# A change to a kernel

A Trainium2 kernel in raw Bass. Each change is traced through the code before it is run; then its result is given, and at the end why.

## The inputs

From the reference program:

~~~python
D_MODEL = 1024
BATCH = 1
SEQ = 128
DEPTH = 2
DEC_BATCH = 1
DEC_SEQ = 256
PAST_LEN = 128
GRID_W = 64
HEAD_DIM = 64
NA_HEADS = 4
NA_WIN_H = 8
NA_WIN_W = 16
MLA_HEADS = 6
MLA_Q_RANK = 256
MLA_KV_RANK = 128
MLA_NOPE_DIM = 64
MLA_ROPE_DIM = 32
MLA_V_DIM = 64
MLA_QK_DIM = MLA_NOPE_DIM + MLA_ROPE_DIM
SWA_HEADS = 6
SWA_KV_HEADS = 2
SWA_WINDOW = 128
ROPE_BASE = 10000.0
Q_BLOCK = 128
N_EXPERTS = 16
N_EXPERT_GROUPS = 4
EXPERTS_PER_GROUP = N_EXPERTS // N_EXPERT_GROUPS
TOP_K = 2
D_EXPERT = 512
RMS_EPS = 1e-6
N_MOD = 6
NA_IN = 3 * NA_HEADS * HEAD_DIM
MLA_IN = MLA_Q_RANK + MLA_KV_RANK + MLA_ROPE_DIM
SWA_IN = (SWA_HEADS + 2 * SWA_KV_HEADS) * HEAD_DIM
IN_WIDTH = NA_IN + MLA_IN + SWA_IN
MIX_WIDTH = NA_HEADS * HEAD_DIM + MLA_HEADS * MLA_V_DIM + SWA_HEADS * HEAD_DIM
kernel_name = "hybrid_prefix_flow_trunk_step"
~~~

The reference program's inputs, by name, type and shape:

~~~text
x_prompt: float32 [1, 128, 1024]
x_sample: float32 [1, 256, 1024]
c: float32 [1, 1024]
cache_na_k: float32 [1, 2, 128, 4, 64]
cache_na_v: float32 [1, 2, 128, 4, 64]
cache_mla_ckv: float32 [1, 2, 128, 128]
cache_mla_kpe: float32 [1, 2, 128, 32]
cache_swa_k: float32 [1, 2, 128, 2, 64]
cache_swa_v: float32 [1, 2, 128, 2, 64]
c_ctx: float32 [1024]
w_ada: float32 [2, 1024, 6144]
b_ada: float32 [2, 6144]
g_attn: float32 [2, 1024]
w_in: float32 [2, 1024, 1824]
g_mla_q: float32 [2, 256]
w_mla_qb: float32 [2, 256, 576]
g_mla_kv: float32 [2, 128]
w_mla_kvb: float32 [2, 128, 768]
na_rpb: float32 [2, 4, 15, 31]
swa_sink: float32 [2, 6]
w_out: float32 [2, 1024, 1024]
g_ffn: float32 [2, 1024]
w_router: float32 [1024, 16]
b_router: float32 [16]
w_gate: float32 [2, 16, 1024, 512]
w_up: float32 [2, 16, 1024, 512]
w_down: float32 [2, 16, 512, 1024]
g_final: float32 [1024]
~~~

## The kernel

This version passes the check below. Parts that the changes do not touch are left out, as marked.

~~~python
from contextlib import ExitStack
import numpy as np
import concourse.bass as bass
from concourse import mybir
F32 = mybir.dt.float32
F32R = mybir.dt.float32r
BF16 = mybir.dt.bfloat16
I32 = mybir.dt.int32
ALU = mybir.AluOpType
ACT = mybir.ActivationFunctionType
AX = mybir.AxisListType
P = 128
D = 1024
KT = D // P
DEPTH = 2
TP = 128
TS = 256
T = TP + TS
NT = T // P
TK = T + 128
GW = 64
GR = TS // GW
HD = 64
NAH, NWH, NWW = 4, 8, 16
MH, QR, KR, ND, RD, VD = 6, 256, 128, 64, 32, 64
QKD = ND + RD
SH, SKV = 6, 2
SWIN = 128
NE, NG, EPG, TOPK = 16, 4, 4, 2
DE = 512
EPS = 1e-6
# ... lines 32 to 37 left out
BIG = 2048.0
TW = 2 * GW
DRS = 2 * GR - 1
# ... lines 41 to 43 left out
PASSES = NT
MOE_CH = 3 * NE
# ... lines 46 to 49 left out
ADA_ALL = ADA_FIRST + ADA_ATT + ADA_ROUTE[0] + ADA_BETWEEN + ADA_ROUTE[1]
# ... lines 51 to 53 left out
STREAM = [[("in", i) for i in IN_ORDER] + [("out", i) for i in range(N_OUT)] for _ in range(DEPTH)]
# ... lines 55 to 57 left out
MOE_AT = [len(x) for x in STREAM]
LAYER_AT = [0, MOE_AT[0] + MOE_CH]
assert all((a + b) % SLOTS == 0 for a, b in zip(MOE_AT, LAYER_AT)) and LAYER_AT[1] % SLOTS == 0
PARTS = {("in", 2): 2, ("in", 3): 6, ("out", 0): 3, ("out", 1): 3}
# ... lines 62 to 69 stand in the diff
KEPT_W = CONST_W - 2 * TS
def constants():
    c = np.zeros((P, CONST_W), np.float32)
    def put(name, v, rows=slice(0, P)):
        a, w = CONST[name]
        c[rows, a:a + w] = v
    i = np.arange(P)
# ... lines 77 to 86 stand in the diff
    put("rotm", r, slice(0, QKD))
    put("iota", i[None, :] + 1)
    t = np.arange(TS)
    row, col = (t // GW).astype(np.float32), (t % GW).astype(np.float32)
    def angles(rot):
        per = rot // 2
        inv = (np.float32(10000.0) ** (-np.arange(0, per, 2, dtype=np.float32) / np.float32(per))).astype(np.float32)
        return np.concatenate([row[:, None] * inv, col[:, None] * inv], axis=-1).astype(np.float32)
    a = angles(HD)
    cs, sn = np.cos(a).T, np.sin(a).T
    put("cos", np.concatenate([cs, cs, cs, cs]))
    put("sin", np.concatenate([-sn, sn, -sn, sn]))
    a = angles(RD)
    cs, sn = np.cos(a).T, np.sin(a).T
    put("cosm", np.concatenate([cs, cs]), slice(ND, QKD))
    put("sinm", np.concatenate([-sn, sn]), slice(ND, QKD))
    q = np.arange(GW)
    start = np.clip(q - NWW // 2, 0, GW - NWW)
    ok = (q[None, :] >= start[:, None]) & (q[None, :] < start[:, None] + NWW)
    put("colmask", np.where(np.concatenate([ok, ok]), 0.0, NEG))
    qp = np.arange(P)
    kp = np.arange(TS)
    put("swamask", np.concatenate([np.where(np.abs(kp[None, :] - (qt * P + qp[:, None])) <= SWIN, 0.0, NEG)
# ... lines 110 to 116 stand in the diff
    return [rows[0]] + [j for pair in zip(rows[1:] + [None], turned) for j in pair if j]
def ada_in_step(i):
    if i % 2 or i // 2 > len(ADA_ATT):
        return []
# ... lines 121 to 125 left out
def job_order():
# ... lines 127 to 149 left out
    at, signalled, busy, where = 0, [0] * NB, [None] * NB, {}
    for j in order:
# ... lines 152 to 156 left out
        before = {busy[k] for k in taken if busy[k] is not None}
# ... lines 158 to 179 left out
    return (PIECES + KT) * l + PIECES * which
def roots_before(l, which):
    return 4 * l + 3 * which
def build(nc, A, C_dram, O):
# ... lines 184 to 193 stand in the diff
        cst = sb("cst", [P, KEPT_W])
        zT = sb("zT", [P, KT, T])
        hT = sb("hT", [P, KT, T])
        vT = sb("vT", [P, 2, P])
        modT = sb("modT", [P, DEPTH, 48, 2])
        gain = sb("gain", [P, 2, KT, 2])
# ... lines 200 to 206 stand in the diff
        st = sb("st", [P, 4, 6, 2])
        nsink = sb("nsink", [P, DEPTH, 3, 2])
        wr = sb("wr", [P, KT, NE])
# ... lines 210 to 223 stand in the diff
                at[0] = base
# ... lines 225 to 231 stand in the diff
        vecs = c3(carve(2 * P), 2)
        swaf = carve(2 * TS)
        qna = c3(carve(2 * T, 0), 2)
        kna = c3(carve(2 * TK), 2)
        vna = c3(carve(4 * NAH * HD), 4)
        kpeT = carve(TK)
        mq = c3(carve(MH * T), MH)
        mk_at = at[0]
        mk = c3(carve(MH * TK), MH)
        mv = c3(carve(4 * MH * VD), 4)
        swq = c3(carve(3 * T), 3)
        swk = carve(TK)
        swv = c3(carve(4 * SKV * HD), 4)
# ... lines 245 to 254 left out
        csk = carve(SKV * HD)
        ckp = carve(QKD)
        sqm = c3(carve(3 * T), 3)
        cq = c3(carve(2 * T, pr_at), 2)
        ropet = c3(carve(2 * TS), 2)
        ckvT = carve(TK)
        bpad = carve(TW)
        swq_sw, swk_sw = hT[:, 3:6, 0:TS], arow[:, 0:TS]
        rows_o = hT[:, 6:8, :].rearrange("p a b -> p (a b)")[:, 0:4 * P + RD]
        grow = c3(carve(2 * D, 0), 2)
        xs_hi, xs_lo = (c3(carve(D, src=work_r), KT) for _ in range(2))
        ysb = c3(carve(2 * D), 2)
        sa = carve(DE)
# ... lines 268 to 277 stand in the diff
        assert at[0] <= 6 * D
        hrow = [grow[:, 0, :], grow[:, 1, :], carve(D, 6 * D)]
        rlog = carve(T)
        yl = carve(2 * NT * D, yl_at).rearrange("p (t k d) -> p t k d", t=NT, k=2)
        def cv(name):
            a, w = CONST[name]
            return cst[:, a:a + w]
        ident, ones = cv("ident"), cv("ones")
        hscr = nc.dram_tensor("hscr", [T, D], F32, kind="Internal").ap()
        yscr = nc.dram_tensor("yscr", [TOPK * T, D], F32, kind="Internal").ap()
        bscr = nc.dram_tensor("bscr", [DEPTH * NAH * DRS, GW * TW], F32, kind="Internal").ap()
        bmscr = nc.dram_tensor("bmscr", [P, DEPTH, 2 * NAH * TS], F32, kind="Internal").ap()
        every_bank = ctx.enter_context(nc.psum_tensor("bank", [P, 8, 512], F32))
        banks = [every_bank[:, b, :] for b in range(8)]
# ... lines 292 to 294 left out
        bS = (bA, bG, bU, bY[0])
# ... lines 296 to 335 left out
        s_rexp = sem("s_rexp")
        s_mask = sem("s_mask")
        s_counted = sem("s_counted")
        s_cnt = sem("s_cnt")
# ... lines 340 to 345 stand in the diff
        s_xt = sem("s_xt")
        s_xh = sem("s_xh")
        s_xs = sem("s_xs")
        s_hi = sem("s_hi")
        s_lo = sem("s_lo")
        s_hu = sem("s_hu")
        s_gd = sem("s_gd")
        s_gu = sem("s_gu")
        s_sg = sem("s_sg")
        s_a = sem("s_a")
        s_at = sem("s_at")
# ... lines 357 to 364 left out
        s_gf = {(l, p): [sem(f"s_g_{l}{p}{i}") for i in range(2)] for l in range(DEPTH) for p in range(1, PASSES)}
        s_scf = {(l, p): [sem(f"s_sc_{l}{p}{i}") for i in range(2)] for l in range(DEPTH) for p in range(1, PASSES)}
# ... lines 367 to 384 left out
        def filled(j, ins):
            ins.then_inc(s_fill[JOB[j][0]], 1)
# ... lines 387 to 391 left out
        def evac(j, ins):
            ins.then_inc(s_evac[JOB[j][0]], 1)
        def read_out(eng, j):
            eng.wait_ge(s_evac[JOB[j][0]], JOB[j][1] + 1)
        class Chain:
            def __init__(self, eng, s):
                self.eng, self.s, self.n = eng, s, 0
            def __call__(self, ins):
                self.n += 1
                ins.then_inc(self.s, 1)
# ... lines 402 to 430 left out
        def chunk_no(l, p, e, kind):
            first = MOE_CH * (PASSES * l + p)
# ... lines 433 to 451 left out
        def _(sp):
# ... lines 453 to 462 left out
            for t in range(NT):
                src = A["x_prompt"][0] if t == 0 else A["x_sample"][0, (t - 1) * P:t * P, :]
                sp.dma_start(xrows[:, t, :], src).then_inc(s_x[t], 16)
            def chunk(l, k, parts):
# ... lines 467 to 473 left out
                for dst, src in parts(ring[slot][:]):
                    sp.dma_start(dst, src).then_inc(s_land[slot], 16)
# ... lines 476 to 506 left out
            for l in range(DEPTH):
# ... lines 508 to 515 left out
                def load(l, p, slot, use, w, e):
                    src = w[l, e] if isinstance(e, int) else w[l, bass.ds(e, 1)].rearrange("a p n -> (a p) n")
                    sp.dma_start(ring[slot][:], src).then_inc(moe_land(l, p, slot, 0)[0], 16)
                def stream(p):
                    n = PASSES * l + p
                    def before(slot):
# ... lines 522 to 529 left out
                    def step(i, u):
                        e = 2 * i + 1 + u
                        for kind, (w, s, back) in enumerate(((wg_d, s_gd, 1), (wu_d, s_gu, 1), (wd_d, s_y, 2))):
# ... lines 533 to 535 left out
                            elif isinstance(i, int) and i == 0:
                                sp.wait_ge((s_gd, s_gu)[slot], n * NE + 1)
# ... lines 538 to 546 left out
                    sp.wait_ge(s_gd, n * NE + NE - 1)
# ... lines 548 to 553 left out
                def skip_streams(p, many):
                    for s in s_land2:
                        wait(sp, s, 16 * (MOE_CH // SLOTS) * ((PASSES - 1) * l + p - 1))
                        for _ in range(many):
                            sp.sem_inc(s, 16 * MOE_CH // SLOTS)
# ... lines 559 to 568 left out
        def _(pe):
            mm = nc.tensor.matmul
# ... lines 571 to 615 left out
            for l in range(DEPTH):
                def ada(j, l=l):
                    kind, x, c = j[0], int(j[1]), int(j[2:])
                    if kind == "A":
                        w = arrived(pe, l, ("ada", x, c)).rearrange("p (k n) -> p k n", k=KT)
                        b = fill_begin((l, j))
                        for k in range(KT):
                            last = mm(b[32 * (k % 4):32 * (k % 4) + 32, :], sil32[:, k, :], w[:, k, :], start=(k < 4), stop=(k >= 4),
                                      skip_group_check=True)
# ... lines 625 to 726 left out
                def scores(i):
# ... lines 728 to 745 left out
                    if t > 0 and g == "swa":
                        for s in range(2):
                            last = mm(b[:, s, 0:TS], identb[:], swab[:, (t - 1) * TS:t * TS], start=False, stop=True,
                                      skip_group_check=True)
# ... lines 750 to 799 left out
                for k in range(KT):
                    h_ready(l, 1, k)
                    last = mm(b[32 * (k % 4):32 * (k % 4) + 32, 0:T], wr32[:, k, :], hT[:, k, :], start=(k < 4), stop=(k >= 4),
                              skip_group_check=True)
# ... lines 804 to 807 left out
                for t in range(NT):
                    last = turn_(b[:, t * P:(t + 1) * P], rlog[:, t * P:(t + 1) * P], ident)
                filled((l, "routerT"), last)
                for i in range(1, 2 * NT):
                    t, h = divmod(i, 2)
                    turn4((l, f"hr{t}{h}"), lambda k: hT[:, 4 * h + k, t * P:(t + 1) * P])
# ... lines 814 to 828 stand in the diff
                for bk in range(NB):
# ... lines 830 to 843 stand in the diff
                        for k in range(KT):
                            last = turn_(bX[k // 4][:, (k % 4) * P:(k % 4 + 1) * P], grow[:, par, k::KT], ident)
                        last.then_inc(s_xt, 1)
                    def product(outs, x_hi, x_lo, slot, m, done):
# ... lines 848 to 850 left out
                        for half, b in enumerate(outs):
                            for k in range(nk):
                                mm(b[:], x_hi[:, k, :], hi[:, k, half, :], start=(k == 0), stop=False)
                                last = mm(b[:], x_lo[:, k, :], hi[:, k, half, :], start=False, stop=False)
                        last.then_inc(s_hu, 1)
                        pe.wait_ge(s_lo, m + 1)
# ... lines 857 to 860 left out
                    def gate_up(e, slots):
                        pe.wait_ge(s_xs, n * NE + e + 1)
                        wait(pe, s_a, n * NE + e)
                        product([bG], xs_hi, xs_lo, slots[0], chunk_no(l, p, e, 0), s_gd)
                        product([bU], xs_hi, xs_lo, slots[1], chunk_no(l, p, e, 1), s_gu)
# ... lines 866 to 869 left out
                    def turn_a(e):
                        pe.wait_ge(s_a, n * NE + e + 1)
                        for k in range(4):
                            last = turn_(bA[:, k * P:(k + 1) * P], sa[:, k::4], ident)
# ... lines 874 to 883 stand in the diff
                        gate_up(e, [place(u, kind)[0] for kind in range(2)])
                        if not last:
                            tokens(e + 1, u, (g0 if u == 0 else g1) + 16 * i + 32)
                        down(e - 1, place(u, 2)[0])
# ... lines 888 to 893 left out
                    step(NE // 2 - 1, 0, last=True)
                    down(NE - 1, SLOTS - 1)
                experts(0)
                pe.wait_ge(s_cnt, l + 1)
# ... lines 898 to 904 stand in the diff
                done = PASSES * (l + 1)
                pe.wait_ge(s_xs, done * NE)
                pe.wait_ge(s_as, done * NE)
# ... lines 908 to 934 left out
        def _(act):
            A_ = nc.scalar.activation
            act.wait_ge(s_silx, 1)
            A_(sil[:, 1, :], sil[:, 0, :], ACT.Exp, scale=-1.0).then_inc(s_silx, 1)
            def copy(j, dst, n, rows=slice(0, P), scale=1.0):
                b = take(act, j)
                src = b[rows, 0:n]
                if len(dst.shape) == 3:
                    src = src.rearrange("p (a b) -> p a b", a=dst.shape[1])
# ... lines 944 to 966 left out
            def ada_row(l, j):
                if j[0] == "A":
                    before = ADA_ALL.index((int(j[1]), int(j[2:]))) - 1
# ... lines 970 to 973 left out
            for l in range(DEPTH):
# ... lines 975 to 1024 left out
                def exps(i):
# ... lines 1026 to 1041 left out
                    for s in range(2):
                        ins = A_(pr[(2 * i + s) % 6][:, 0:n], b[:, s], ACT.Exp, bias=st[:, r, 0, s:s + 1],
# ... lines 1044 to 1072 left out
                A_(rw[:, 0, :], rw[:, 0, :], ACT.Exp, scale=-1.0).then_inc(s_rexp, 1)
# ... lines 1074 to 1080 left out
                def experts(p):
                    n = PASSES * l + p
                    def upper(e, kind, slot, i=0, use=0):
# ... lines 1084 to 1086 left out
                        if not (isinstance(e, int) and e == 0):
                            act.wait_ge(s_hu, m - 1)
                            act.wait_ge(s_lo, m - 1)
                        A_(w_hi[:, slot % 2, :], ring[slot][:], ACT.Copy).then_inc(s_hi, 1)
                    def tokens_upper(e):
                        act.wait_ge(s_xt, n * NE + e + 1)
                        wait(act, s_gu, n * NE + e)
                        A_(xs_hi[:, 0:4, :], bX[0][:].rearrange("p (k s) -> p k s", k=4), ACT.Copy)
                        A_(xs_hi[:, 4:8, :], bX[1][:].rearrange("p (k s) -> p k s", k=4), ACT.Copy).then_inc(s_xh, 1)
                    def silu(e):
                        act.wait_ge(s_gd, n * NE + e + 1)
                        wait(act, s_at, n * NE + e)
                        A_(sa, bG[:], ACT.Silu).then_inc(s_sg, 1)
                    def turned_upper(e):
                        act.wait_ge(s_at, n * NE + e + 1)
                        wait(act, s_y, n * NE + e)
                        A_(aT_hi, bA[:].rearrange("p (k s) -> p k s", k=4), ACT.Copy).then_inc(s_ah, 1)
                    def rows_out(e, par, stored):
# ... lines 1105 to 1107 left out
                        A_(ysb[:, par, 512:1024], bY[1][:], ACT.Copy).then_inc(s_ys, 1)
# ... lines 1109 to 1142 left out
                def skip_experts(p, many):
                    act.wait_ge(s_ys, NE * (PASSES * l + p))
# ... lines 1145 to 1149 left out
                act.wait_ge(s_further, (PASSES - 1) * (l + 1))
                for t in range(NT):
                    act.dma_start(yl[:, t], yscr.rearrange("(k t p) d -> t p k d", k=TOPK, p=P)[t]).then_inc(s_yl[t], 16)
# ... lines 1153 to 1157 left out
        @block.vector
        def _(v):
            tt, ts, stt, tc = (nc.vector.tensor_tensor, nc.vector.tensor_scalar, nc.vector.scalar_tensor_tensor,
                               nc.vector.tensor_copy)
# ... lines 1162 to 1167 stand in the diff
                b = take(v, name)
                evac(name, tc(vT[:, i, 0:n], b[:, 0:n]))
            read_out(v, "vecB")
            tc(sil[:, 0, :], vT[:, 1, 0:16]).then_inc(s_silx, 1)
            v.wait_ge(s_silx, 2)
            chain(ts(sil[:, 2, :], sil[:, 1, :], 1.0, None, ALU.add))
            chain(nc.vector.reciprocal(sil[:, 1, :], sil[:, 2, :]))
            nc.vector.memset(sil32[:, :, 2:32], 0.0)
            tt(sil32[:, :, 0:2].rearrange("p k c -> p c k"), sil[:, 0, :].rearrange("p (c k) -> p c k", c=2),
               sil[:, 1, :].rearrange("p (c k) -> p c k", c=2), ALU.mult).then_inc(s_sil, 1)
            for t in range(NT):
                b = take(v, f"x{t}0")
                evac(f"x{t}0", tc(zT[:, 0:4, t * P:(t + 1) * P], b[:].rearrange("p (a b) -> p a b", a=4)))
            read_out(v, "x20")
            read_out(v, "x21")
            def rsqrt(j, nfeat):
# ... lines 1184 to 1188 left out
                x, y, t1, t2, xh = ns[:, 0, :], ns[:, 1, :], ns[:, 2, :], ns[:, 3, :], ns[:, 5, :]
                ins = ts(x, b[:, 0:NT], 1.0 / nfeat, EPS, ALU.mult, ALU.add)
# ... lines 1191 to 1198 left out
                for i in range(3):
                    chain(tt(t1, y, y, ALU.mult))
                    chain(tt(t2, t1, xh, ALU.mult))
                    ins = stt(y, t2, 1.5, y, ALU.add, ALU.mult)
                    if i < 2:
                        chain(ins)
                ins.then_inc(s_root, 1)
# ... lines 1206 to 1220 left out
            def normalise(j, l, which):
                b = take(v, j)
                def modulate(k):
                    for cond in range(2):
                        x = hT[:, k, sel(cond)]
                        ins = ts(x, x, gain[:, which, k, cond:cond + 1], modT[:, l, 24 * which + k, cond:cond + 1],
                                 ALU.mult, ALU.add)
                    ins.then_inc(s_hv, 1)
                for k in range(KT):
                    ins = tt(hT[:, k, :], zT[:, k, :], b[:, 0:T], ALU.mult)
# ... lines 1231 to 1233 left out
                    elif k % 2 == 0:
                        ins.then_inc(s_xn, 1)
# ... lines 1236 to 1239 left out
            def normalise_last(j):
                b = take(v, j)
                for k in range(KT):
                    ins = stt(hT[:, k, :], zT[:, k, :], vT[:, 1, 16 + k:17 + k], b[:, 0:T], ALU.mult, ALU.mult)
                    if k == KT // 2 - 1:
                        ins.then_inc(s_hv, 1)
                evac(j, ins)
            for l in range(DEPTH):
# ... lines 1248 to 1256 left out
                for i in range(2):
                    b = take(v, (l, f"cq{i}"))
                    ins = tc(cq[:, i, :], b[:, 0:T])
# ... lines 1260 to 1263 left out
                tt(sqm[:, 0:2, :], cq, cq, ALU.mult).then_inc(s_sqm, 1)
# ... lines 1265 to 1267 left out
                tt(sqm[:, 2, :], ckvT[:, 0:T], ckvT[:, 0:T], ALU.mult).then_inc(s_sqm, 1)
# ... lines 1269 to 1273 left out
                for i in range(2):
                    ins = stt(cq[:, i, :], cq[:, i, :], vT[:, 1, 24 + 2 * l + i:25 + 2 * l + i], b[:, 0:T], ALU.mult, ALU.mult)
# ... lines 1276 to 1289 left out
                sw, mla = ("cos", "sin"), ("cosm", "sinm")
# ... lines 1291 to 1299 left out
                rope((l, "rkp"), kpeT[mr, TP:T], lambda b: b[mr, 0:TS], mla, mr, ropet[mr, 1, :]).then_inc(s_kr, 1)
# ... lines 1301 to 1311 left out
                def top(i):
# ... lines 1313 to 1316 left out
                    if pair < 2 and t > 0:
                        v.wait_ge(s_bm, 16 * (l + 1))
                        first = (t - 1) * NAH + 2 * pair
                        chain(tt(b[:, :, 0:TS], b[:, :, 0:TS], bm[:, first:first + 2, :], ALU.add))
                    ins = nc.vector.tensor_reduce(st[:, r, 0, :], b, AX.X, ALU.max, negate=True)
                    if pair >= 5:
                        chain(ins)
                        chain(tt(st[:, r, 0, :], st[:, r, 0, :], nsink[:, l, pair - 5, :], ALU.min))
                        ins = tt(st[:, r, 2, :], st[:, r, 0, :], nsink[:, l, pair - 5, :], ALU.subtract)
                    ins.then_inc(s_max, 1)
                def norm(i):
# ... lines 1328 to 1337 left out
                    for s in range(2):
                        x = pr[(2 * i + s) % 6][:, 0:n]
                        ts(x, x, st[:, r, 4, s:s + 1], None, ALU.mult).then_inc(s_nrm, 1)
# ... lines 1341 to 1355 left out
                def add_squares(n):
# ... lines 1357 to 1359 left out
                    tt(sq_sum, sq_sum, sq_new[n % 2], ALU.add).then_inc(s_sqadd, 1)
                for n in range(KT):
                    b = take(v, (l, f"op{n}"))
                    for cond in range(2):
                        x = zT[:, n, sel(cond)]
                        ins = stt(x, b[:, sel(cond)], modT[:, l, 16 + n, cond:cond + 1], x, ALU.mult, ALU.add)
# ... lines 1366 to 1376 left out
                R = [rw[:, i, :] for i in range(12)]
                def g4(x):
                    return x.rearrange("p (g e) -> p g e", e=EPG)
                def te(x):
                    return x.rearrange("p (t e) -> p t e", t=NT)
                def spread4(x, which):
                    y = g4(x)
                    return (y.unsqueeze(2) if which == "i" else y.unsqueeze(3)).to_broadcast([P, y.shape[1], EPG, EPG])
                before = cv("before").rearrange("p (j i) -> p j i", j=EPG)
# ... lines 1386 to 1395 left out
                evac((l, "routerT"), nc.vector.tensor_reduce(
                    te(R[0]), b[:, 0:T].rearrange("p (t g r) -> p t r g", t=NT, g=4)[:, :, 0:NE, :], AX.X, ALU.add))
                v.wait_ge(s_rexp, l + 1)
                chain(ts(R[1], R[0], 1.0, None, ALU.add))
                chain(nc.vector.reciprocal(R[2], R[1]))
                chain(tt(te(R[3]), te(R[2]), brt[:].unsqueeze(1).to_broadcast([P, NT, NE]), ALU.add))
                beaten(R[3], R[5], NT * NG)
                chain(ts(R[5], R[5], TOPK - 0.5, None, ALU.is_lt))
                chain(tt(R[6], R[3], R[5], ALU.mult))
# ... lines 1405 to 1457 stand in the diff
                        tt(ring_r[slot][:], ring[slot][:], w_hi[:, slot % 2, :].bitcast(F32), ALU.subtract).then_inc(s_lo, 1)
                    def tokens_rest(e):
                        v.wait_ge(s_xh, n * NE + e + 1)
                        for h in range(2):
                            ins = tt(xs_lo[:, 4 * h:4 * h + 4, :], bX[h][:].rearrange("p (k s) -> p k s", k=4),
                                     xs_hi[:, 4 * h:4 * h + 4, :].bitcast(F32), ALU.subtract)
                        ins.then_inc(s_xs, 1)
                    def activate(e, par):
                        tc(gcol[:, par:par + 1], gsl[:, e:e + 1] if isinstance(e, int) else gsl[:, bass.ds(e, 1)]).then_inc(s_gcol, 1)
                        v.wait_ge(s_gcol, n * NE + e + 1)
                        v.wait_ge(s_gu, n * NE + e + 1)
                        v.wait_ge(s_sg, n * NE + e + 1)
                        stt(sa, bU[:], gcol[:, par:par + 1], sa, ALU.mult, ALU.mult).then_inc(s_a, 1)
# ... lines 1471 to 1484 stand in the diff
                    rest(1, 0, place(0, 0)[0])
                    turned_rest(0)
                    rest(1, 1, place(0, 1)[0])
# ... lines 1488 to 1505 left out
                experts(0)
                v.wait_ge(s_cnt, l + 1)
                most = v.value_load(cnti[0:1, 0:1], min_val=0, max_val=T)
# ... lines 1509 to 1515 stand in the diff
                def add_rows(t):
                    v.wait_ge(s_yl[t], 16 * (l + 1))
                    tt(yl[:, t, 0, :], yl[:, t, 0, :], yl[:, t, 1, :], ALU.add).then_inc(s_ysum, 1)
# ... lines 1519 to 1521 left out
                for t in range(NT):
                    cond = 1 if t == 0 else 0
                    for h in range(2):
# ... lines 1525 to 1529 left out
                        for k in range(4):
                            x = zT[:, 4 * h + k, t * P:(t + 1) * P]
                            ins = stt(x, b[:, k * P:(k + 1) * P], modT[:, l, 40 + 4 * h + k, cond:cond + 1], x, ALU.mult, ALU.add)
# ... lines 1533 to 1540 left out
        def _(g):
# ... lines 1542 to 1545 left out
            for l in range(DEPTH):
                g.dma_start(sinks[:, l, :], A["swa_sink"][l:l + 1, :].to_broadcast([P, SH])).then_inc(s_bs, 16)
            g.dma_start(brt[:], A["b_router"].rearrange("(o e) -> o e", o=1).to_broadcast([P, NE])).then_inc(s_bs, 16)
# ... lines 1549 to 1553 left out
            def masked_bias(l):
                for qr in range(GR):
                    for h in range(NAH):
                        src = bass.AP(bscr.tensor, ((l * NAH + h) * DRS + GR - 1 - qr) * GW * TW + GW - 1,
                                      [[TW - 1, GW], [GW * TW, GR], [1, GW]])
                        dst = bm_made[GW * (qr % 2):GW * (qr % 2 + 1), NAH * (qr // 2) + h, :]
                        g.dma_start(dst.rearrange("p (r c) -> p r c", r=GR), src).then_inc(s_bmd, 16)
                g.wait_ge(s_bmd, 16 * GR * NAH * (l + 1))
                b3 = bm_made.rearrange("p h (r c) -> p (h r) c", c=GW)
                nc.gpsimd.tensor_tensor(b3, b3, cv("colmask").unsqueeze(1).to_broadcast([P, 2 * NAH * GR, GW]), ALU.add)\
# ... lines 1564 to 1567 left out
            for l in range(DEPTH):
# ... lines 1569 to 1572 left out
                for dst, src in ((cnk, A["cache_na_k"][0, l].rearrange("t h d -> t (h d)")), (cck, A["cache_mla_ckv"][0, l]),
# ... lines 1574 to 1576 left out
                    g.dma_start(dst, src).then_inc(s_cache, 16)
# ... lines 1578 to 1588 left out
                nc.gpsimd.tensor_copy(mk[ND:QKD, :, :], kpeT[ND:QKD, :].unsqueeze(1).to_broadcast([RD, MH, TK])).then_inc(s_kpr, 1)
                read_out(g, (l, "rows2"))
                for name, src in (("new_na_k", rows_o[:, 0:2 * P]), ("new_mla_ckv", rows_o[:, 2 * P:3 * P]),
# ... lines 1592 to 1596 left out
                    g.dma_start(dst, src).then_inc(s_store, 16)
                g.wait_ge(s_bs, 16 * 4)
                g.wait_ge(s_o, 8 * (l + 1))
                nc.gpsimd.memset(wr32[:, :, NE:32], 0.0).then_inc(s_wr, 1)
                nc.gpsimd.tensor_copy(wr32[:, :, 0:NE], wr[:]).then_inc(s_wr, 1)
# ... lines 1602 to 1604 left out
                def experts(p):
                    n = PASSES * l + p
                    for e in range(-2, NE + 2):
                        if e + 2 < NE:
# ... lines 1609 to 1620 stand in the diff
                most = g.value_load(cnti[0:1, 0:1], min_val=0, max_val=T)
                def experts_and_scatters(p):
                    experts(p)
                    for k in range(2):
# ... lines 1625 to 1631 left out
OUTS = [("y_prompt", (1, TP, D)), ("y_sample", (1, TS, D)), ("new_na_k", (1, DEPTH, TP, NAH, HD)),
# ... lines 1633 to 1651 left out
~~~

## The check

Each version is built for the chip and then run in the instruction-level simulator with its race detector on. The run must end, and the outputs must be finite and agree with the reference within bounds. A version can fail by a data race, a semaphore race, a deadlock, NaN or inf, wrong values, a read of memory that it has not written, or a refusal by the build. The simulator fills memory that was never written with NaN and refuses most reads of bytes that still belong to an earlier tile.

## Change 1, to the kernel above

~~~diff
--- before.py
+++ after.py
@@ -62,8 +62,8 @@
 NB = 6
 CONST = {}
 _at = 0
-for _n, _w in (("ident", P), ("ones", P), ("tri", P), ("rot", P), ("rotm", QKD), ("iota", P), ("cos", TS), ("sin", TS),
-               ("cosm", TS), ("sinm", TS), ("colmask", GW), ("before", 16), ("tokid", NT), ("swamask", 2 * TS)):
+for _n, _w in (("ident", P), ("ones", P), ("tri", P), ("rotm", QKD), ("iota", P), ("cos", TS), ("sin", TS),
+               ("cosm", TS), ("sinm", TS), ("colmask", GW), ("before", 16), ("tokid", 2 * NT), ("swamask", 2 * TS)):
     CONST[_n] = (_at, _w)
     _at += _w
 CONST_W = _at
@@ -77,10 +77,6 @@
     put("ident", np.eye(P))
     put("ones", 1.0)
     put("tri", (i[:, None] < i[None, :]))
-    sw = (i // HD) * HD + (i % HD + HD // 2) % HD
-    r = np.zeros((P, P))
-    r[sw, i] = 1
-    put("rot", r)
     r = np.zeros((QKD, QKD))
     j = np.arange(RD)
     r[ND + (j + RD // 2) % RD, ND + j] = 1
@@ -110,7 +106,7 @@
                                    for qt in range(2)], axis=1))
     e = np.arange(EPG)
     put("before", np.tile((e[None, :] < e[:, None]).astype(np.float32).reshape(1, 16), (P, 1)))
-    put("tokid", i[:, None] + P * np.arange(NT)[None, :] - BIG)
+    put("tokid", np.stack(np.broadcast_arrays(i[:, None], P * np.arange(NT)[None, :] - BIG), axis=-1).reshape(P, 2 * NT))
     return c
 def ada_jobs(chunks):
     rows, turned = [f"A{x}{c}" for x, c in chunks], [f"B{x}{c}" for x, c in chunks]
@@ -184,10 +180,14 @@
     with ExitStack() as ctx:
         def sb(name, shape, dt=F32):
             return ctx.enter_context(nc.sbuf_tensor(name, shape, dt))
-        def both(name, shape):
+        def both(name, shape, halves=False):
             with ExitStack() as first:
                 plain = first.enter_context(nc.sbuf_tensor(name, shape, F32))
-            return plain, sb(name + "_r", shape, F32R)
+            if not halves:
+                return plain, sb(name + "_r", shape, F32R)
+            with ExitStack() as first:
+                rounded = first.enter_context(nc.sbuf_tensor(name + "_r", shape, F32R))
+            return plain, rounded, sb(name + "_h", shape[:-1] + [2 * shape[-1]], BF16)
         def sem(name):
             return ctx.enter_context(nc.semaphore(name))
         ring, ring_r = zip(*(both(f"ring{i}", [P, CW]) for i in range(SLOTS)))
@@ -200,7 +200,7 @@
         sil = sb("sil", [P, 3, 16])
         sil32 = sb("sil32", [P, KT, 32])
         arow = sb("arow", [P, 512])
-        identb = sb("identb", [P, P], BF16)
+        identb, onesb, trib, iotab = (sb(name, [P, P], BF16) for name in ("identb", "onesb", "trib", "iotab"))
         swab = sb("swab", [P, 2 * TS], BF16)
         sinks = sb("sinks", [P, DEPTH, SH])
         ns = sb("ns", [P, 6, NT])
@@ -210,14 +210,14 @@
         brt = sb("brt", [P, NE])
         cnt = sb("cnt", [P, 4])
         cnti = sb("cnti", [P, 2], I32)
-        idxg = sb("idxg", [P, NE], I32)
-        idxs = sb("idxs", [P, NE], I32)
+        idx = sb("idx", [P, NE, 2], I32)
+        slotf = sb("slotf", [P, NG, EPG, 2])
         gsl = sb("gsl", [P, NE])
         gcol = sb("gcol", [P, 2])
         wqb = sb("wqb", [P, 2, MH * QKD])
         wkvb = sb("wkvb", [P, MH * (ND + VD)])
         WORK = 16384
-        work, work_r = both("work", [P, WORK])
+        work, work_r, work_h = both("work", [P, WORK], halves=True)
         at = [0]
         def carve(n, base=None, src=work):
             if base is not None:
@@ -225,7 +225,7 @@
             a = at[0]
             at[0] += n
             assert at[0] <= WORK, at[0]
-            return src[:, a:a + n]
+            return src[:, 2 * a:2 * at[0]] if src is work_h else src[:, a:a + n]
         def c3(v, a):
             return v.rearrange("p (a b) -> p a b", a=a)
         xrows = c3(carve(NT * D, 0), NT)
@@ -268,10 +268,11 @@
         aT_hi, aT_lo = (c3(carve(DE, src=work_r), 4) for _ in range(2))
         yl_at = at[0]
         w_hi = c3(carve(2 * CW, src=work_r), 2)
-        vals = carve(NT * NE * 4, src=work_r).rearrange("p (t e c) -> p t e c", t=NT, e=NE)
+        vals = carve(NT * NE * 7 // 2, src=work_h).rearrange("p (t e c) -> p t e c", t=NT, e=NE)
+        maskh, rankh = (carve(NT * NE // 2, src=work_h) for _ in range(2))
         rank = carve(NT * NE)
-        wr32 = c3(carve(KT * 32), KT)
-        onehot = carve(2 * NT * EPG * P, 2 * D, work_r).rearrange("p (b t e s) -> p b t e s", b=2, t=NT, e=EPG)
+        wr32 = c3(carve(KT * 32, 2 * D), KT)
+        onehot = carve(NG * NT * EPG * P // 2, 2 * D, work_h).rearrange("p (b t e s) -> p b t e s", b=NG, t=NT, e=EPG)
         rw = c3(carve(12 * 48), 12)
         cmp1 = carve(192).rearrange("p (g j i) -> p g j i", j=4, i=4)
         cmp2 = carve(192).rearrange("p (g j i) -> p g j i", j=4, i=4)
@@ -340,6 +341,9 @@
         s_oneh = sem("s_oneh")
         s_slotp = sem("s_slotp")
         s_slot = sem("s_slot")
+        s_wts = sem("s_wts")
+        s_slotw = sem("s_slotw")
+        s_gsl = sem("s_gsl")
         s_gcol = sem("s_gcol")
         s_rest = sem("s_rest")
         s_g = [sem(f"s_g{i}") for i in range(2)]
@@ -814,15 +818,15 @@
                 for j in route[3:5]:
                     ada(j)
                 pe.wait_ge(s_mask, l + 1)
-                m = rw[:, 4, :].rearrange("p (t e) -> p t e", t=NT)
+                m = maskh.rearrange("p (t e) -> p t e", t=NT)
                 b = fill_begin((l, "rank"))
                 for t in range(NT):
                     for t2 in range(t):
-                        mm(b[:, t * NE:(t + 1) * NE], ones, m[:, t2, :], start=(t2 == 0), stop=False)
-                    last = mm(b[:, t * NE:(t + 1) * NE], cv("tri"), m[:, t, :], start=(t == 0), stop=True)
+                        mm(b[:, t * NE:(t + 1) * NE], onesb[:], m[:, t2, :], start=(t2 == 0), stop=False)
+                    last = mm(b[:, t * NE:(t + 1) * NE], trib[:], m[:, t, :], start=(t == 0), stop=True)
                 filled((l, "rank"), last)
                 for t in range(NT):
-                    last = mm(banks[7][:, 0:NE], ones, m[:, t, :], start=(t == 0), stop=(t == NT - 1))
+                    last = mm(banks[7][:, 0:NE], onesb[:], m[:, t, :], start=(t == 0), stop=(t == NT - 1))
                 last.then_inc(s_counted, 1)
                 for j in route[5:]:
                     ada(j)
@@ -830,14 +834,21 @@
                     pe.wait_ge(s_evac[bk], sum(JOB[j][0] == bk for j in LIST[:LIST.index((l, "y00") if l else (1, BETWEEN[0]))]))
                 def experts(p):
                     n = PASSES * l + p
+                    def by_slot(q, at_, what, n_):
+                        for t in range(NT):
+                            for e in range(EPG):
+                                c = at_ + e * n_
+                                last = mm(bS[q][:, c:c + n_], onehot[:, q, t, e, :], vals[:, t, q * EPG + e, what:what + n_],
+                                          start=(t == 0 and e == 0), stop=(t == NT - 1), skip_group_check=True)
+                        return last
                     for q in range(NG):
                         pe.wait_ge(s_oneh, n * NG + q + 1)
-                        for t in range(NT):
-                            for e in range(EPG):
-                                c = e * 4
-                                last = mm(bS[q][:, c:c + 4], onehot[:, q % 2, t, e, :], vals[:, t, q * EPG + e, :],
-                                          start=(t == 0 and e == 0), stop=(t == NT - 1), skip_group_check=True)
-                        last.then_inc(s_slotp, 1)
+                        by_slot(q, 0, 0, 4).then_inc(s_slotp, 1)
+                    pe.wait_ge(s_wts, l + 1)
+                    for q in range(NG):
+                        pe.wait_ge(s_slot, n * NG + q + 1)
+                        last = by_slot(q, 16, 4, 3)
+                    last.then_inc(s_slotw, 1)
                     def tokens(e, par, land):
                         pe.wait_ge(gathers(l, p)[0][par], land)
                         wait(pe, s_xs, n * NE + e)
@@ -874,10 +885,9 @@
                         last.then_inc(s_at, 1)
                     g0, g1 = gathers(l, p)[1]
                     tokens(0, 0, g0 + 16)
-                    pe.wait_ge(s_slot, NG * n + 3)
+                    pe.wait_ge(s_gsl, n + 1)
                     gate_up(0, (0, 1))
                     tokens(1, 1, g1 + 16)
-                    pe.wait_ge(s_slot, NG * (n + 1))
                     turn_a(0)
                     def step(i, u, last=False):
                         e = 2 * i + 1 + u
@@ -898,7 +908,7 @@
                 most = pe.value_load(cnti[0:1, 0:1], min_val=0, max_val=T)
                 def skip_experts(p, many):
                     pe.wait_ge(s_y, NE * (PASSES * l + p))
-                    for s, k in ((s_slotp, NG), (s_xt, NE), (s_hu, MOE_CH), (s_gd, NE), (s_gu, NE), (s_at, NE),
+                    for s, k in ((s_slotp, NG), (s_slotw, 1), (s_xt, NE), (s_hu, MOE_CH), (s_gd, NE), (s_gu, NE), (s_at, NE),
                                  (s_y, NE)):
                         pe.sem_inc(s, many * k)
                 further_passes(pe, most, experts, skip_experts)
@@ -1162,6 +1172,9 @@
             chain = Chain(v, s_chainv)
             v.wait_ge(s_const, 16)
             tc(identb[:], ident)
+            tc(onesb[:], ones)
+            tc(trib[:], cv("tri"))
+            tc(iotab[:], cv("iota"))
             v.wait_ge(s_swaf, 16)
             tc(swab[:], swaf)
             for name, i, n in (("vecA", 0, P), ("vecB", 1, 30)):
@@ -1405,53 +1418,65 @@
                 chain(nc.vector.tensor_reduce(R[7][:, 0:NT * NG], g4(R[6]), AX.X, ALU.add))
                 beaten(R[7][:, 0:NT * NG], R[8][:, 0:NT * NG], NT)
                 chain(ts(R[8][:, 0:NT * NG], R[8][:, 0:NT * NG], 0.5, None, ALU.is_lt))
-                tt(g4(R[4]), g4(R[5]), R[8][:, 0:NT * NG].unsqueeze(2).to_broadcast([P, NT * NG, EPG]), ALU.mult)\
+                tid = cv("tokid").rearrange("p (t c) -> p t c", c=2)
+                tc(vals[:, :, :, 0:2], tid.unsqueeze(2).to_broadcast([P, NT, NE, 2]))
+                tc(vals[:, :, :, 2], tid[:, :, 0:1].to_broadcast([P, NT, NE]))
+                tt(g4(maskh), g4(R[5]), R[8][:, 0:NT * NG].unsqueeze(2).to_broadcast([P, NT * NG, EPG]), ALU.mult)\
                     .then_inc(s_mask, 1)
                 for j in route[3:5]:
                     ada(l, j)
                 v.wait_ge(s_mask, l + 1)
-                chain(tt(R[6], R[2], R[4], ALU.mult))
-                chain(nc.vector.tensor_reduce(R[9][:, 0:NT], te(R[6]), AX.X, ALU.add))
-                chain(nc.vector.reciprocal(R[9][:, 4:4 + NT], R[9][:, 0:NT]))
-                chain(tt(te(R[6]), te(R[6]), R[9][:, 4:4 + NT].unsqueeze(2).to_broadcast([P, NT, NE]), ALU.mult))
-                chain(tc(vals[:, :, :, 2], te(R[6])))
-                tt(vals[:, :, :, 3], te(R[6]), vals[:, :, :, 2].bitcast(F32), ALU.subtract)
-                chain(tt(cmp1, spread4(R[4], "i"), before.unsqueeze(1).to_broadcast([P, NT * NG, EPG, EPG]), ALU.mult))
+                chain(tt(cmp1, spread4(maskh, "i"), before.unsqueeze(1).to_broadcast([P, NT * NG, EPG, EPG]), ALU.mult))
                 chain(nc.vector.tensor_reduce(g4(R[10]), cmp1, AX.X, ALU.add))
-                chain(ts(R[10], R[10], float(T), None, ALU.mult))
-                tid = cv("tokid").unsqueeze(2).to_broadcast([P, NT, NE])
-                tc(vals[:, :, :, 0], tid)
-                chain(tt(vals[:, :, :, 1], te(R[10]), tid, ALU.add))
+                chain(stt(vals[:, :, :, 3], te(R[10]), float(T), tid[:, :, 1:2].to_broadcast([P, NT, NE]), ALU.mult, ALU.add))
                 b = take(v, (l, "rank"))
-                evac((l, "rank"), stt(rank, b[:, 0:NT * NE], 1.0, R[4], ALU.add, ALU.mult))
+                stt(rankh, b[:, 0:NT * NE], 1.0, maskh, ALU.add, ALU.mult)
+                evac((l, "rank"), stt(rank, b[:, 0:NT * NE], 1.0, maskh, ALU.add, ALU.mult))
                 for j in route[5:]:
                     ada(l, j)
                 read_out(v, (l, "rank"))
+                def weights():
+                    chain(tt(R[6], R[2], maskh, ALU.mult))
+                    chain(nc.vector.tensor_reduce(R[9][:, 0:NT], te(R[6]), AX.X, ALU.add))
+                    chain(nc.vector.reciprocal(R[9][:, 4:4 + NT], R[9][:, 0:NT]))
+                    chain(tt(te(R[6]), te(R[6]), R[9][:, 4:4 + NT].unsqueeze(2).to_broadcast([P, NT, NE]), ALU.mult))
+                    chain(tc(vals[:, :, :, 4], te(R[6])))
+                    chain(tt(te(R[7]), te(R[6]), vals[:, :, :, 4], ALU.subtract))
+                    chain(tc(vals[:, :, :, 5], te(R[7])))
+                    tt(vals[:, :, :, 6], te(R[7]), vals[:, :, :, 5], ALU.subtract).then_inc(s_wts, 1)
                 def experts(p):
                     n = PASSES * l + p
                     if p:
                         ts(rank, rank, -float(P), None, ALU.add).then_inc(s_rest, 1)
                         v.wait_ge(s_rest, (PASSES - 1) * l + p)
+                        chain(tc(rankh, rank))
                         v.wait_ge(s_y, n * NE)
                         for k in range(2):
                             v.wait_ge(gathers(l, p - 1)[0][k], gathers(l, p - 1)[1][k] + G_PASS[k])
                             v.wait_ge(scatters(l, p - 1)[0][k], scatters(l, p - 1)[1] + SC_PASS)
-                    rk = te(rank)
+                    rk = te(rankh)
                     def slots(q):
                         v.wait_ge(s_slotp, NG * n + q + 1)
-                        sl = bS[q][:, 0:4 * EPG].rearrange("p (e c) -> p e c", c=4)
-                        c = slice(EPG * q, EPG * (q + 1))
-                        ts(idxg[:, c], sl[:, :, 0], BIG, None, ALU.add)
-                        ts(idxs[:, c], sl[:, :, 1], BIG, None, ALU.add)
-                        nc.vector.tensor_reduce(gsl[:, c], sl[:, :, 2:4], AX.X, ALU.add).then_inc(s_slot, 1)
+                        pairs = bS[q][:, 0:4 * EPG].rearrange("p (e c b) -> p e c b", e=EPG, c=2)
+                        chain(nc.vector.tensor_reduce(slotf[:, q], pairs, AX.X, ALU.add))
+                        ts(idx[:, EPG * q:EPG * (q + 1), :], slotf[:, q], BIG, None, ALU.add).then_inc(s_slot, 1)
+                    def gate_weights():
+                        v.wait_ge(s_slotw, n + 1)
+                        for q in range(NG):
+                            sl = bS[q][:, 16:16 + 3 * EPG].rearrange("p (e c) -> p e c", c=3)
+                            ins = nc.vector.tensor_reduce(gsl[:, EPG * q:EPG * (q + 1)], sl, AX.X, ALU.add)
+                        ins.then_inc(s_gsl, 1)
                     for q in range(NG):
                         if q >= 2:
                             slots(q - 2)
                         for t in range(NT):
-                            ins = tt(onehot[:, q % 2, t], cv("iota").unsqueeze(1).to_broadcast([P, EPG, P]),
+                            ins = tt(onehot[:, q, t], iotab[:].unsqueeze(1).to_broadcast([P, EPG, P]),
                                      rk[:, t, q * EPG:(q + 1) * EPG].unsqueeze(2).to_broadcast([P, EPG, P]), ALU.is_equal)
                         ins.then_inc(s_oneh, 1)
                     slots(NG - 2)
+                    slots(NG - 1)
+                    if p == 0:
+                        weights()
                     def rest(e, kind, slot):
                         m = chunk_no(l, p, e, kind)
                         v.wait_ge(s_hi, m + 1)
@@ -1471,14 +1496,14 @@
                     def turned_rest(e):
                         v.wait_ge(s_ah, n * NE + e + 1)
                         tt(aT_lo, bA[:].rearrange("p (k s) -> p k s", k=4), aT_hi.bitcast(F32), ALU.subtract).then_inc(s_as, 1)
+                    gate_weights()
                     rest(0, 0, 0)
-                    slots(NG - 1)
                     tokens_rest(0)
                     if p == 0:
                         v.wait_ge(s_counted, l + 1)
                         chain(nc.vector.tensor_reduce(cnt[:, 0:1], banks[7][:, 0:NE], AX.X, ALU.max))
                         tc(cnti[:, 0:1], cnt[:, 0:1]).then_inc(s_cnt, 1)
-                    v.wait_ge(s_slot, NG * (n + 1))
+                    v.wait_ge(s_gsl, n + 1)
                     rest(0, 1, 1)
                     activate(0, 0)
                     tokens_rest(1)
@@ -1509,7 +1534,7 @@
                 def skip_experts(p, many):
                     v.wait_ge(s_lo, MOE_CH * (PASSES * l + p))
                     v.wait_ge(s_as, NE * (PASSES * l + p))
-                    for s, k in ((s_rest, 1), (s_oneh, NG), (s_slot, NG), (s_gcol, NE), (s_xs, NE), (s_lo, MOE_CH),
+                    for s, k in ((s_rest, 1), (s_oneh, NG), (s_slot, NG), (s_gsl, 1), (s_gcol, NE), (s_xs, NE), (s_lo, MOE_CH),
                                  (s_a, NE), (s_as, NE)):
                         v.sem_inc(s, many * k)
                 further_passes(v, most, experts, skip_experts)
@@ -1609,12 +1634,12 @@
                             g.wait_ge(s_slot, NG * n + min((e + 2) // EPG, NG - 1) + 1)
                             wait(g, s_xt, n * NE + max(e + 1, 0))
                             g.indirect_dma_start(grow[:, e % 2, :], None, hscr,
-                                                 bass.IndirectOffsetOnAxis(ap=idxg[:, e + 2:e + 3], axis=0),
+                                                 bass.IndirectOffsetOnAxis(ap=idx[:, e + 2, 0:1], axis=0),
                                                  bounds_check=bound_h, oob_is_err=False).then_inc(gathers(l, p)[0][e % 2], 16)
                         if e < 2:
                             continue
                         g.wait_ge(s_ys, n * NE + e - 1)
-                        g.indirect_dma_start(yscr, bass.IndirectOffsetOnAxis(ap=idxs[:, e - 2:e - 1], axis=0), ysb[:, e % 2, :], None,
+                        g.indirect_dma_start(yscr, bass.IndirectOffsetOnAxis(ap=idx[:, e - 2, 1:2], axis=0), ysb[:, e % 2, :], None,
                                              bounds_check=bound_y, oob_is_err=False).then_inc(scatters(l, p)[0][e % 2], 16)
                 experts(0)
                 g.wait_ge(s_cnt, l + 1)
~~~

### Trace

1. Hunks in order.
 - CONST drops `rot` and widens `tokid` to `2 * NT`.
 - `both` gains a BF16 alias, `work_h`.
 - New BF16 tiles `onesb`, `trib`, `iotab`. `idxg`/`idxs` become `idx` [P,16,2], and `slotf` is new.
 - `vals` becomes 7 BF16 columns; `maskh` and `rankh` are new. `wr32` moves to word 2048, and `onehot` gets four BF16 buffers.
 - New semaphores `s_wts`, `s_slotw`, `s_gsl`.
 - PE: rank matmuls in BF16, then slot matmuls in two rounds, columns 0:16 and 16:28 of `bS[q]`.
 - Vector: `vals` fill, `weights()`, `slots()` with a `chain`, `gate_weights()`, and `chain(tc(rankh, rank))` for p > 0.
 - Skip lists gain `s_slotw` on PE and `s_gsl` on vector.
 - GpSimd: offsets come from `idx`.

2. Space: do the carves still fit? `vals` takes 3·16·7/2 = 168 words, `maskh` and `rankh` 24 each, `rank` 48: 264 in all. The earlier sequence took 192 + 48 + 256 = 496. `onehot` takes 4·3·4·128/2 = 3072 words, equal to the former 2·3·4·128, so it again covers 2048 to 5120 and `rw` still starts at 5120. With `rw` 576 and the two 192-word cmp buffers the end is 6080, under 6144. The work area closes. The three new BF16 tiles take 768 bytes a partition, while `rot` gives back 512 and `tokid` adds 12.

3. Is BF16 exact here? `tokid` column 0 is i ≤ 127. Column 1 is 128t − 2048, a multiple of 128 of magnitude at most 16·128. Column 3 is 384·k + 128t − 2048, again a small multiple of 128. For a chosen token, (i) + (128t − 2048) + 2048 gives i + 128t; an empty slot gives 2048, out of bounds as before. Ranks above 256 may round in `rankh`, but they round to at least 256 and cannot equal 1..128. Later passes take `rankh` afresh from the fp32 `rank`. The weight is split into three BF16 parts and summed. Values hold.

4. Does the second round into `bS[q]` spoil the first? Its `start` at t = 0, e = 0 clears has_written bits over the bank, not data, by the Trainium skill's PSUM page. Columns 16:28 for e = 1..3 at t = 0 then overwrite and later t add. PE also runs `pe.wait_ge(s_slot, n * NG + q + 1)` first, so vector has finished reading bank q. `gate_weights` reads the banks after `s_slotw`, and PE waits on `s_gsl` before `gate_up` writes bG. No collision.

5. Does `onehot` (2048–5120) collide with `xs_hi`? PE issues the second round before `tokens(0)`. Matmuls complete in program order by the TensorE page, and ACT writes `xs_hi` only after `s_xt`. The reads are over by then. `wr32`, now at 2048, is read by the router matmuls before `filled` of "routerT", and vector writes `onehot` long after taking that job. It also covers part of `vna` (words 1792–2816); GpSimd writes it after `s_o` reaches 8(l+1), whose increments are left out.

6. Does the p = 0 handshake turn into a cycle? Vector: onehot 0..3 interleaved with slots 0..1, slots 2, slots 3, `weights()`, `gate_weights`. PE: four first rounds, `s_wts` ≥ l+1, four second rounds with `s_slot` ≥ 1..4, `s_slotw`. Every wait points to an earlier producer. Skipped passes add 1 to `s_slotw` and to `s_gsl`, so n+1 stays right at n = 3 for layer 1. `s_wts` is raised once a layer and waited at l+1. `s_slot` still rises four per pass.

7. Which added instructions lie inside `experts(p)` for p ≥ 1 and use a counted semaphore not in a skip list? `slots(q)` holds `chain(nc.vector.tensor_reduce(slotf[:, q], pairs, AX.X, ALU.add))`, four calls per pass, and p > 0 also has `chain(tc(rankh, rank))`. `Chain.__call__` does `self.n += 1` when the program is traced and `ins.then_inc(self.s, 1)` when the instruction executes. The rest of the class is left out; from its use as the read-after-write fence it waits for the count `self.n`.

8. How do the older lines in a later pass fence themselves? `ts(rank, ...)` uses `s_rest`, `gcol` uses `s_gcol`, and both stand in the vector skip list. The one printed older `chain` in `experts` sits under `if p == 0`, outside the conditional passes. The former `slots` had no chain at all. So in later passes these fences depended on compensable semaphores only.

9. Count it. Let C be the chain count after `experts(0)` in layer 0. Tracing pass 1 raises `n` by 1 + 4 = 5, to C+5; pass 2 raises it to C+10. Should the device skip both, `skip_experts` adds to `s_rest, s_oneh, s_slot, s_gsl, s_gcol, s_xs, s_lo, s_a, s_as`. `s_chainv` is absent, so it stays at C. The next vector chain, for example in a `rsqrt` (`chain(tt(t1, y, y, ALU.mult))`), gets n ≥ C+11 while the semaphore can reach only C+1. Vector waits for ever, and PE, ACT and GpSimd stall behind it.

10. Could it escape? Only if both further passes run, or if `further_passes` raises `s_chainv` itself. That function's body is left out; nothing printed passes the chain to it. Whether a pass is skipped depends on the greatest expert count `most`. 384 tokens times 2 choices over 16 experts averages 48, well under 128, so at least one skipped pass is very likely; only a count above 256 runs everything.

11. GpSimd offsets: `idx[:, e + 2, 0:1]` is a [P,1] int32 slice written before `s_slot`, and the wait `min((e+2)//EPG, NG-1)+1` covers group q = 3 at count 4. `maskh` is written before `s_mask` rises. At p = 0 `rankh` has no increment of its own, but a later vector instruction's evac is awaited on the same strict FIFO engine.

12. Weighing: arithmetic, PSUM use and aliasing close on the printed lines. The fault is the uncompensated chain in conditional passes, met at the first vector chain after a skipped pass. The forecast is a hang.

Verdict before the run: it deadlocks (chance of passing: 9 in 100).

### Result

The version deadlocked.

~~~text
DeadlockException: Deadlock detected!
simulate(): machine quiescent with 25 timeline(s) still parked — deadlock:
  core 0 I-10886: parked on SemWait { wait: SyncWait { sync_type: semaphore, id: 106, ant_name: Some("s_chainv"), wait_mode: sem_ge_imm, wait_value: Some(160), wait_reg: None }, receive_overhead_ns: 7 }
  core 0 I-12520: parked on SemWait { wait: SyncWait { sync_type: semaphore, id: 218, ant_name: Some("s_evac5"), wait_mode: sem_ge_imm, wait_value: Some(23), wait_reg: None }, receive_overhead_ns: 8 }
  core 0 I-385: parked on SemWait { wait: SyncWait { sync_type: semaphore, id: 212, ant_name: Some("s_fill5"), wait_mode: sem_ge_imm, wait_value: Some(19), wait_reg: None }, receive_overhead_ns: 0 }
[cut]
~~~

## Trying a fix

Step 9 found it: I-10886 waits for `s_chainv` at 160, a target likely ten too high after two skipped passes. `skip_experts` on vector can supply `NG + 1` per skipped pass; its list is where `s_gsl` already gets a credit. The message is cut.

~~~diff
--- before.py
+++ after.py
@@ -1535,5 +1535,5 @@
                     v.wait_ge(s_lo, MOE_CH * (PASSES * l + p))
                     v.wait_ge(s_as, NE * (PASSES * l + p))
-                    for s, k in ((s_rest, 1), (s_oneh, NG), (s_slot, NG), (s_gsl, 1), (s_gcol, NE), (s_xs, NE), (s_lo, MOE_CH),
+                    for s, k in ((s_rest, 1), (s_chainv, NG + 1), (s_oneh, NG), (s_slot, NG), (s_gsl, 1), (s_gcol, NE), (s_xs, NE), (s_lo, MOE_CH),
                                  (s_a, NE), (s_as, NE)):
                         v.sem_inc(s, many * k)
~~~

A skipped pass now adds the five counts that tracing it added to `n`: one for `rankh` and four in `slots`. The chain of `weights()` runs only at p = 0 and needs no credit. The added increments come on vector after its earlier chain waits, so a semaphore race is unlikely. The remaining risk is layer 1, which the hang hid: reuse of `wr32`, `vals` and `onehot` words there is untested. No space changes. Chance of passing: 85 in 100.

The patched version passed the check.

The pass bears out that five counts for each skipped pass are enough, so the patch cures the fault; it was not run on a chip. That five is also exact follows from the printed calls; lines 1488 to 1505, inside vector's `experts`, are left out. It adds no wait and gives up no part of the change. `NG + 1` is tied by hand to the chained calls in passes 1 and 2. That the target was ten too high rests on the left-out `further_passes`; the pass fits it, but does not show which passes ran.

## Why change 1 failed

A fence that counts while the program is built must be credited on every path that leaves the counted instructions out, where later code still waits on that count. The rule follows from `Chain.__call__`, which raises `self.n` even for a pass that the device may skip. Before the change `s_rest`, restored by the skip list, fenced the update of `rank` in the later passes. A chip would hang too (not run): the Trainium skill's page on debugging hangs names unsatisfiable semaphore waits as a cause.

The trace in hindsight. The forecast was right, by the true cause: step 7 found the chained calls in `experts(p)`, and step 9 decided it by the count.

One phrase in step 12 is false: "aliasing close on the printed lines". Step 5 itself leaves the `s_o` increments unseen, and it tested `xs_hi` but not `xs_lo` or `ysb`, which `onehot` (2048 to 5120) also overlaps. "PSUM use" in that sentence does not close on the printed lines either: PE runs `tokens(0, 0, g0 + 16)`, which writes `bX`, before it waits on `s_gsl`, and the line that assigns `bX` its banks is not printed. Steps 7, 9 and 10 lean on the unprinted rest of `Chain` and on the unprinted body of `further_passes`; the parked wait and the pass after the credit bear that reading out. The patched version keeps the aliasing, so the simulator raised no objection to it; that settles nothing about a chip.

To carry over. When a change adds a fence inside passes that the device may skip, and later code still waits on its count, check that its semaphore stands in the skip list with the pass's exact count; a counter that advances at trace time inside skippable code cannot serve later waits unless the skip restores it.
